# Start-up rework of the K, V and Q projections to chunk-major weights with six open accumulators, plus a paired step for feed-forward up-blocks 6 and 7

A Trainium2 kernel in Tile, reviewed for correctness before it was run.

## The reference

~~~python
import math
import jax, jax.numpy as jnp
from jax import lax
import numpy as np
D_MODEL = 1024
BATCH = 1
SEQ = 512
DEPTH = 1
CHUNK = 64
N_MEM = 256
EPS = 1e-6
NEG_INF = -1e30
N_NORMS = 6
BRANCH_DIM = D_MODEL // 2
N_BRANCH = 3
HEAD_DIM = 64
A_Q_HEADS = BRANCH_DIM // HEAD_DIM
A_KV_HEADS = 2
A_GROUP = A_Q_HEADS // A_KV_HEADS
A_Q_DIM = A_Q_HEADS * HEAD_DIM
A_KV_DIM = A_KV_HEADS * HEAD_DIM
WINDOW = 128
WINDOW_CHUNKS = WINDOW // CHUNK
ATT_BLOCK = 128
SGU_CHUNK = 128
SGU_GROUPS = 4
SGU_DIM = BRANCH_DIM
SGU_GROUP_DIM = SGU_DIM // SGU_GROUPS
POOL_WINDOWS = (2, 4, 8, 16)
POOL_GROUPS = 4
POOL_DIM = BRANCH_DIM
POOL_GROUP_DIM = POOL_DIM // POOL_GROUPS
IN_SIZES = (A_Q_DIM, A_KV_DIM, A_KV_DIM, SGU_DIM, SGU_DIM, POOL_DIM, N_BRANCH * D_MODEL)
IN_DIM = A_Q_DIM + 2 * A_KV_DIM + 2 * SGU_DIM + POOL_DIM + N_BRANCH * D_MODEL
MEM_HEADS = 4
MEM_HEAD_DIM = 128
MEM_DIM = MEM_HEADS * MEM_HEAD_DIM
D_FF = 4 * D_MODEL
kernel_name = "hybrid_gated_parallel_streaming_trunk"
def rmsnorm(x, g):
    xf = x.astype(jnp.float32)
    y = xf * lax.rsqrt(jnp.mean(xf * xf, axis=-1, keepdims=True) + EPS)
    return (y * g.astype(jnp.float32)).astype(x.dtype)
def split_columns(proj):
    parts, start = [], 0
    for size in IN_SIZES:
        parts.append(proj[..., start:start + size])
        start += size
    return parts
def window_sink_attention(q, k, v, sinks):
    B, S, _ = q.shape
    nb = S // ATT_BLOCK
    qb = q.reshape(B, nb, ATT_BLOCK, A_KV_HEADS, A_GROUP, HEAD_DIM)
    def band(t):
        t = t.reshape(B, S, A_KV_HEADS, HEAD_DIM)
        t = jnp.pad(t, ((0, 0), (ATT_BLOCK, 0), (0, 0), (0, 0)))
        t = t.reshape(B, nb + 1, ATT_BLOCK, A_KV_HEADS, HEAD_DIM)
        return jnp.concatenate([t[:, :-1], t[:, 1:]], axis=2)
    kb, vb = band(k), band(v)
    s = jnp.einsum('bnqhgd,bnkhd->bnhgqk', qb, kb).astype(jnp.float32) * (1.0 / math.sqrt(HEAD_DIM))
    blk = jnp.arange(nb)[:, None, None]
    qpos = blk * ATT_BLOCK + jnp.arange(ATT_BLOCK)[None, :, None]
    kpos = (blk - 1) * ATT_BLOCK + jnp.arange(2 * ATT_BLOCK)[None, None, :]
    qc, kc = qpos // CHUNK, kpos // CHUNK
    valid = (kpos >= 0) & (kc <= qc) & (kc >= qc - WINDOW_CHUNKS)
    s = jnp.where(valid[None, :, None, None], s, NEG_INF)
    sink = sinks.astype(jnp.float32).reshape(A_KV_HEADS, A_GROUP)[None, None, :, :, None, None]
    m = jnp.maximum(jnp.max(s, axis=-1, keepdims=True), sink)
    p = jnp.exp(s - m)
    p = p / (jnp.sum(p, axis=-1, keepdims=True) + jnp.exp(sink - m))
    o = jnp.einsum('bnhgqk,bnkhd->bnqhgd', p.astype(v.dtype), vb)
    return o.reshape(B, S, A_Q_DIM)
def spatial_gating(u, v, g_sgu, w_s, b_s):
    B, S, _ = u.shape
    nc = S // SGU_CHUNK
    u = jax.nn.gelu(u)
    v = rmsnorm(jax.nn.gelu(v), g_sgu)
    vb = v.reshape(B, nc, SGU_CHUNK, SGU_GROUPS, SGU_GROUP_DIM)
    pc = jnp.arange(SGU_CHUNK) // CHUNK
    mask = pc[None, :] <= pc[:, None]
    w = jnp.where(mask[None], w_s, 0.0).astype(v.dtype)
    sp = jnp.einsum('gij,bnjgc->bnigc', w, vb) + b_s.T[:, :, None].astype(v.dtype)
    return u * sp.reshape(B, S, SGU_DIM)
def multiscale_pool(c, w_pool, pool_scale):
    B, S, _ = c.shape
    cs = jnp.cumsum(c.astype(jnp.float32), axis=1)
    t = jnp.arange(S)
    outs = []
    for gi, w in enumerate(POOL_WINDOWS):
        cg = cs[..., gi * POOL_GROUP_DIM:(gi + 1) * POOL_GROUP_DIM]
        lag = jnp.pad(cg, ((0, 0), (w, 0), (0, 0)))[:, :S]
        cnt = jnp.minimum(t + 1, w).astype(jnp.float32)[None, :, None]
        outs.append((cg - lag) / cnt)
    pooled = jnp.concatenate(outs, axis=-1).astype(c.dtype) - c
    pooled = pooled.reshape(B, S, POOL_GROUPS, POOL_GROUP_DIM)
    mixed = jnp.einsum('bsgc,gcd->bsgd', pooled, w_pool).reshape(B, S, POOL_DIM)
    return mixed * pool_scale
def memory_attention(h, mem_n, w_q, w_kv, w_o):
    B, S, _ = h.shape
    q = (h @ w_q).reshape(B, S, MEM_HEADS, MEM_HEAD_DIM)
    kv = mem_n @ w_kv
    k = kv[..., :MEM_DIM].reshape(B, N_MEM, MEM_HEADS, MEM_HEAD_DIM)
    v = kv[..., MEM_DIM:].reshape(B, N_MEM, MEM_HEADS, MEM_HEAD_DIM)
    s = jnp.einsum('bshd,bmhd->bhsm', q, k).astype(jnp.float32) * (1.0 / math.sqrt(MEM_HEAD_DIM))
    p = jax.nn.softmax(s, axis=-1).astype(h.dtype)
    o = jnp.einsum('bhsm,bmhd->bshd', p, v).reshape(B, S, MEM_DIM)
    return o @ w_o
def setup_inputs(seed: int = 0) -> dict:
    key = jax.random.key(seed)
    ks = jax.random.split(key, 20)
    f32 = jnp.float32
    def dense(k, shape, fan_in):
        return jax.random.normal(k, shape, f32) * (fan_in ** -0.5)
    return {
        "x": jax.random.normal(ks[0], (BATCH, SEQ, D_MODEL), f32),
        "mem": jax.random.normal(ks[1], (BATCH, N_MEM, D_MODEL), f32),
        "g_norm": 1.0 + 0.1 * jax.random.normal(ks[2], (DEPTH, N_NORMS, D_MODEL), f32),
        "g_mem": 1.0 + 0.1 * jax.random.normal(ks[3], (DEPTH, D_MODEL), f32),
        "w_in": dense(ks[4], (DEPTH, D_MODEL, IN_DIM), D_MODEL),
        "attn_sinks": 0.5 * jax.random.normal(ks[5], (DEPTH, A_Q_HEADS), f32),
        "w_spatial": dense(ks[6], (DEPTH, SGU_GROUPS, SGU_CHUNK, SGU_CHUNK), SGU_CHUNK),
        "b_spatial": 1.0 + 0.1 * jax.random.normal(ks[7], (DEPTH, SGU_GROUPS, SGU_CHUNK), f32),
        "g_sgu": 1.0 + 0.1 * jax.random.normal(ks[8], (DEPTH, SGU_DIM), f32),
        "w_pool": dense(ks[9], (DEPTH, POOL_GROUPS, POOL_GROUP_DIM, POOL_GROUP_DIM), POOL_GROUP_DIM),
        "pool_scale": 1.0 + 0.1 * jax.random.normal(ks[10], (DEPTH, POOL_DIM), f32),
        "w_branch": dense(ks[11], (DEPTH, N_BRANCH, BRANCH_DIM, D_MODEL), BRANCH_DIM),
        "w_out": dense(ks[12], (DEPTH, D_MODEL, D_MODEL), D_MODEL),
        "w_q_mem": dense(ks[13], (DEPTH, D_MODEL, MEM_DIM), D_MODEL),
        "w_kv_mem": dense(ks[14], (DEPTH, D_MODEL, 2 * MEM_DIM), D_MODEL),
        "w_o_mem": dense(ks[15], (DEPTH, MEM_DIM, D_MODEL), MEM_DIM),
        "w_up": dense(ks[16], (DEPTH, D_MODEL, D_FF), D_MODEL),
        "w_down": dense(ks[17], (DEPTH, D_FF, D_MODEL), D_FF),
    }
def reference(x, mem, g_norm, g_mem, w_in, attn_sinks, w_spatial, b_spatial, g_sgu,
              w_pool, pool_scale, w_branch, w_out, w_q_mem, w_kv_mem, w_o_mem, w_up, w_down):
    B, S, _ = x.shape
    for l in range(DEPTH):
        h = rmsnorm(x, g_norm[l, 0])
        q, k, v, su, sv, pc, gate = split_columns(h @ w_in[l])
        ya = window_sink_attention(q, k, v, attn_sinks[l])
        yb = spatial_gating(su, sv, g_sgu[l], w_spatial[l], b_spatial[l])
        yc = multiscale_pool(pc, w_pool[l], pool_scale[l])
        branches = jnp.stack([ya, yb, yc], axis=2)
        proj = jnp.einsum('bsnc,ncd->bsnd', branches, w_branch[l])
        gates = jax.nn.sigmoid(gate.reshape(B, S, N_BRANCH, D_MODEL))
        merged = jnp.sum(gates * proj, axis=2)
        x = x + rmsnorm(merged @ w_out[l], g_norm[l, 1])
        hm = rmsnorm(x, g_norm[l, 2])
        mem_n = rmsnorm(mem, g_mem[l])
        ym = memory_attention(hm, mem_n, w_q_mem[l], w_kv_mem[l], w_o_mem[l])
        x = x + rmsnorm(ym, g_norm[l, 3])
        hf = rmsnorm(x, g_norm[l, 4])
        yf = jnp.square(jax.nn.relu(hf @ w_up[l])) @ w_down[l]
        x = x + rmsnorm(yf, g_norm[l, 5])
    return x
_drawn_inputs = setup_inputs
def setup_inputs(seed=0):
    import zlib
    import numpy as np
    out = dict(_drawn_inputs(seed))
    spreads = {}
    factors = {'attn_sinks': 23.983}
    for name, (base, spread) in spreads.items():
        noise = np.random.default_rng([zlib.crc32(name.encode()), seed]).standard_normal(out[name].shape)
        drawn = base * np.exp(spread * noise) if base else spread * noise
        out[name] = __import__('jax').numpy.asarray(drawn.astype(out[name].dtype))
    for name, factor in factors.items():
        out[name] = (out[name] * factor).astype(out[name].dtype)
    return out
~~~

## The kernel before

This version passed the check below.

Parts that the change does not touch are left out, as marked.

~~~python
import math
from contextlib import ExitStack
import numpy as np
import concourse.bass as bass
import concourse.tile as tile
from concourse import mybir
from concourse._compat import with_exitstack
F32 = mybir.dt.float32
F32R = mybir.dt.float32r
AF = mybir.ActivationFunctionType
ALU = mybir.AluOpType
AX = mybir.AxisListType
P = 128
D = 1024
S = 512
NT = S // P
KD = D // P
HALF = 256
M = 256
EPS = 1e-6
NEG = -8e30
NSLOT, NHALF, NBIG = 27, 9, 8
NRING = 6
WARM = 10
LAG = 2
FILL0 = 2
AHEAD = 4
UPK, UP0 = 4, 5
NPAIR = (2, 4, 4, 4)
FIRST = (0, 4, 12, 20, 28)
T_Q = 0
T_K = T_Q + 4
T_V = T_K + 1
T_SV = T_V + 1
T_SU = T_SV + 4
T_PC = T_SU + 4
T_GATE = T_PC + 4
T_BR = T_GATE + 24
T_OUT = T_BR + 12
T_QM = T_OUT + 8
T_KM = T_QM + 4
T_VM = T_KM + 4
T_OM = T_VM + 4
T_UP = T_OM + 4
T_DN = T_UP + 32
START = (T_K, T_V, T_Q)
N_W = T_DN + 32
C_ID, C_MA, C_M0, C_RC = 0, 128, 384, 640
C_N = 672
V_G, V_GM, V_PS = 0, 48, 56
V_N = 60
@with_exitstack
def trunk(ctx: ExitStack, tc: tile.TileContext, xT, xt0, memT, wst, cst, vec, rows, wsp, wpl, out):
    nc = tc.nc
    tn = ctx.enter_context(tc.tile_pool(name="tn", bufs=1))
    per = ctx.enter_context(tc.tile_pool(name="per", bufs=1))
    wp = ctx.enter_context(tc.tile_pool(name="wp", bufs=1))
    sl = ctx.enter_context(tc.tile_pool(name="sl", bufs=1))
    p1 = ctx.enter_context(tc.tile_pool(name="p1", bufs=1, space=bass.MemoryType.PSUM))
    cp = ctx.enter_context(ExitStack())
    pp = cp.enter_context(tc.tile_pool(name="pp", bufs=7, space=bass.MemoryType.PSUM))
    cs = per.tile([P, C_N], F32, name="cs")
    vc = per.tile([P, 64], F32, name="vc")[:, :V_N]
    ident = cs[:, C_ID:C_ID + P]
    ones = tn.tile([P, 1], F32, name="ones")
    mhalf = tn.tile([P, 4], F32, name="mhalf")
    def slot(name, dt=F32, shape=None):
        return sl.tile(shape or [P, S], dt, name=name, tag="slot", bufs=NSLOT)
    late, extra = [], []
    def half(name):
        return late[1].tile([P, HALF], F32, name=name, tag="half", bufs=NHALF)
    def tiny(name, bufs=3):
        return tn.tile([P, 4], F32, name=name, tag=name, bufs=bufs)
    def pair(name, shape=None):
        return slot(name + "h", F32R, shape), slot(name + "l", F32R, shape)
    def pair_of(pool, name):
        return tuple(pool.tile([P, S], F32R, name=name + z, tag="act", bufs=2 * KD) for z in "hl")
    nbank = [0]
    def bank(name="ps"):
        nbank[0] += 1
        return (pp if nbank[0] % 8 else p1).tile([P, 512], F32, name=name, tag="ps" if nbank[0] % 8 else "t0")
    keep = tc.keep_in_program_order
    def mm(*args, **kw):
        keep(nc.tensor.matmul(*args, **kw))
    def turn(o, i):
        keep(nc.tensor.transpose(o, i, ident))
    wdma = {}
    nparts = [0]
    def parts_of(name, shape=None):
        nparts[0] += 1
        more = nparts[0] % (NRING + len(extra))
        pool, n = (extra[more], 1) if more < len(extra) else (wp, NRING)
        return tuple(pool.tile(shape or [P, 1024], F32R, name=f"w{c}{name}", tag=f"w{c}", bufs=n) for c in ("hi", "lo"))
    nraw = [0]
    def wraw(i):
        nraw[0] += 1
        pool = late[0] if len(extra) > 1 and nraw[0] % 2 else wp
        return pool.tile([P, 1024], F32, name=f"wraw{i}", tag="wraw", bufs=2)
    def wtiles(i):
        return wraw(i), *parts_of(i)
    def wtile(i, fence=()):
        raw, hi, lo = wtiles(i)
        wdma[i] = nc.sync.dma_start(raw, wst[i]).ins
        with ExitStack() as c:
            for ins in fence:
                c.enter_context(tc.issue_after(ins))
            split(hi, lo, raw)
        return hi, lo
    def after(i, dst, src):
        with tc.issue_after(wdma[i]):
            nc.sync.dma_start(dst, src)
    def free(ins):
        return ins
    def split(hi, lo, src, order=free):
        return (order(nc.scalar.copy(hi, src)).ins,
                order(nc.vector.tensor_tensor(lo, src, hi.bitcast(F32), op=ALU.subtract)).ins)
    def split_scaled(hi, lo, src, g, order=free):
        order(nc.scalar.activation(hi, src, AF.Identity, scale=g))
        order(nc.vector.scalar_tensor_tensor(lo, src, g, hi.bitcast(F32), op0=ALU.mult, op1=ALU.subtract))
    def mm3(o, a, b, first, last):
        mm(o, lhsT=a[0], rhs=b[0], start=first, stop=False)
        mm(o, lhsT=a[0], rhs=b[1], start=False, stop=False)
        mm(o, lhsT=a[1], rhs=b[0], start=False, stop=last)
    def blk(w, j, n=P):
        return tuple(z[:, j * n:(j + 1) * n] for z in w)
    def cut(act, lo, hi):
# ... lines 127 to 129 left out
    def gemm(w, act, j0, nk, ps, lo=0, hi=S):
        for k in range(nk):
            mm3(ps, blk(w, j0 + k), cut(act[k], lo, hi), k == 0, k == nk - 1)
    def sqacc(sacc, src, first, n, eng=None, order=free):
        if first:
            order(nc.scalar.activation(sacc, src, AF.Square))
        else:
            sq = half("sq") if n == HALF else slot("sq")
            order(nc.scalar.activation(sq, src, AF.Square))
            order((eng or nc.vector).tensor_tensor(sacc, sacc, sq, op=ALU.add))
    class Rstd:
        def __init__(self, sacc, n, dim=D):
            self.t = n // P
            ps = bank()
            for i in range(self.t):
                mm(ps[:, i:i + 1], lhsT=sacc[:, i * P:(i + 1) * P], rhs=ones, start=True, stop=True)
            ms, self.rs = tiny("ms"), tiny("rs", 4)
            nc.vector.tensor_scalar(ms[:, :self.t], ps[:, :self.t], 1.0 / dim, EPS, op0=ALU.mult, op1=ALU.add)
            nc.gpsimd.tensor_tensor(self.rs[:, :self.t], ms[:, :self.t], mhalf[:, :self.t], op=ALU.pow)
        def spread(self):
            ps = bank()
            for i in range(self.t):
                mm(ps[:, i * P:(i + 1) * P], lhsT=self.rs[:, i:i + 1].broadcast_to([P, P]), rhs=ident,
                   start=True, stop=True)
            return ps[:, :self.t * P]
        def copied(self):
            n = self.t * P
            t = half("rb") if n == HALF else slot("rb")
            self.end = nc.vector.tensor_copy(t, self.spread()).ins
            return t
    with ExitStack() as c1:
        a = c1.enter_context(tc.tile_pool(name="a", bufs=1))
        def whole(name, dt=F32, shape=None):
            return a.tile(shape or [P, 4, HALF], dt, name=name, tag="s", bufs=8)
        rows2 = [a.tile([P, 2, S], F32, name=f"xr{i}", tag="wq", bufs=4) for i in range(4)]
        prob = {0: whole("s0")}
        warm, ps = slot("warm"), bank()
        nc.vector.memset(warm[:, :P], 0.0)
        nc.vector.memset(ones, 1.0)
        nc.vector.memset(mhalf, -0.5)
        for _ in range(WARM):
            mm(ps[:, :P], lhsT=warm[:, :P], rhs=warm[:, :P], start=True, stop=True)
        x0 = [slot(f"x0_{k}") for k in range(KD)]
        xg = [pair(f"xg{k}") for k in range(KD)]
        sink = tn.tile([P, 8], F32, name="sink")
        raw = {i: wtiles(START[i]) for i in range(3)}
        order = [("x", 0), ("w", 0, 0, 256), ("w", 1, 0, 256), ("x", 1), ("x", 2), ("w", 0, 256, 512), ("w", 1, 256, 512),
                 ("x", 3), ("w", 0, 512, 1024), ("w", 1, 512, 1024), ("x", 4), ("x", 5), ("x", 6), ("x", 7)]
        nc.sync.dma_start(vc, vec)
        for o in order:
            if o[0] == "x":
                (nc.sync if o[1] else nc.scalar).dma_start(x0[o[1]], xT[o[1] * P:(o[1] + 1) * P, :])
            else:
                nc.sync.dma_start(raw[o[1]][0][:, o[2]:o[3]], wst[START[o[1]], :, o[2]:o[3]])
        nc.scalar.activation(warm[:, P:2 * P], warm[:, :P], AF.Identity)
        nc.sync.dma_start(raw[2][0], wst[START[2]])
        nc.sync.dma_start(cs, cst)
        nc.sync.dma_start(sink, rows[0:1, 0:8].broadcast_to([P, 8]))
        for o in order:
            if o[0] == "x":
                split_scaled(*xg[o[1]], x0[o[1]], vc[:, V_G + o[1]:V_G + o[1] + 1], keep)
            else:
                c = slice(o[2], o[3])
                r, h, l = raw[o[1]]
                split(h[:, c], l[:, c], r[:, c], keep)
        sacc = slot("sacc")
        for k in range(KD):
            if k == 3:
                split(*raw[2][1:], raw[2][0], keep)
            sqacc(sacc, x0[k], k == 0, S, order=keep)
        def block(i, w=None, fence=()):
            ps = bank()
            gemm(w or wtile(i, fence), xg, 0, KD, ps)
            return ps
        def scaled(ps, name):
            t = slot(name)
            nc.vector.tensor_tensor(t, ps, rb0, op=ALU.mult)
            return t
        pk, pv = bank(), bank()
        for k in range(KD):
            for ps, w in ((pk, raw[0][1:]), (pv, raw[1][1:])):
                mm3(ps, blk(w, k), xg[k], k == 0, k == KD - 1)
        pq = [block(T_Q, raw[2][1:])]
        r0 = Rstd(sacc, S)
        pq.append(block(T_Q + 1))
        rb0 = r0.copied()
        vs = scaled(pv, "vs")
        def slot1(name, dt=F32, shape=None):
            return a.tile(shape or [P, S], dt, name=name, tag="slot1", bufs=4)
        kk = slot1("kh", F32R), slot1("kl", F32R)
        split(*kk, scaled(pk, "ks"))
        vh, vl = (slot1(z, F32R, [P, NT, P]) for z in ("vh", "vl"))
        q = []
        for b in range(4):
            if b > 1:
                pq.append(block(T_Q + b))
            q.append(pair(f"q{b}"))
            qend = split(*q[b], scaled(pq[b], f"qs{b}"))
        def quad(name, dt=F32R):
            return a.tile([P, 4, S], dt, name=name, tag="y", bufs=4)
        yah, yal = quad("yah"), quad("yal")
        nsink = tn.tile([P, 8], F32, name="nsink")
        with tc.issue_after(r0.end):
            nc.vector.tensor_scalar_mul(nsink, sink, -1.0)
        units = [(n, h) for n in range(NT) for h in range(2)]
        ptr, exps, ends, stats, maxed = {}, [], {}, {}, {}
        raws = {}
        def products(n):
            ks = max(n - 1, 0) * P
            ps = {(h, bp): bank() for bp in range(2) for h in range(2)}
            for b in range(4):
                for x, y, z in ((0, 0, 0), (0, 1, 1), (1, 0, 2)):
                    for h in range(2):
                        r = slice(h * 64, (h + 1) * 64)
                        mm(ps[h, b // 2][:, b % 2 * 256:(b % 2 + 1) * 256], lhsT=q[b][x][r, n * P:(n + 1) * P],
                           rhs=kk[y][r, ks:ks + 256], start=z == 0, stop=z == 2)
            for h in range(2):
                raws[2 * n + h] = [ps[h, bp] for bp in range(2)]
        def scores(i):
            n, h = units[i]
            mo = C_MA if n else C_M0
            mask = cs[:, mo:mo + 256].unsqueeze(1).broadcast_to([P, 2, 256])
            if i:
# ... lines 253 to 261 left out
            for b in range(4):
                z = prob[i][:, b, :]
                nc.scalar.activation(z, z, AF.Exp, bias=ng[:, b:b + 1], scale=0.125, accum_out=den[:, b:b + 1])
            exps.append(nc.scalar.activation(es, es, AF.Exp).ins)
            stats[i] = es, den, rd
        def normalised(i):
# ... lines 268 to 273 left out
        def turned(i):
            n, h = units[i]
            ptr[i] = tuple(whole(f"t{i}{z}", F32R, [P, 2, S]) for z in "hl")
            for kb in range(2 if n else 1):
                pt = bank()
                for b in range(4):
                    turn(pt[:, b * P:(b + 1) * P], prob[i][:, b, kb * P:(kb + 1) * P])
                with tc.high_priority():
                    ends[i] = split(*(z[:, kb, :] for z in ptr[i]), pt)
        def mixed(i):
            n, h = units[i]
            r = slice(h * 64, (h + 1) * 64)
            ks = max(n - 1, 0)
            po = bank()
            nb = 2 if n else 1
            for kb in range(nb):
                mm3(po, (vh[:, ks + kb, :], vl[:, ks + kb, :]), tuple(z[:, kb, :] for z in ptr[i]), kb == 0, kb == nb - 1)
            po4 = po[r].rearrange("p (b i) -> p b i", b=4)
            split(yah[r, :, n * P:(n + 1) * P], yal[r, :, n * P:(n + 1) * P], po4)
        def fence(j):
            i = j - FILL0 - AHEAD
            if i >= 0:
                return exps[min(i, len(exps) - 1)], maxed[min(i, len(exps) - 1)]
            return qend if j > 1 else (r0.end,)
        ssv = tn.tile([P, NT], F32, name="ssv")
        vn, wsv = [], []
        def vgate(t):
            if not wsv:
                wsv.extend(wtile(T_SV + i, fence(8 + i)) for i in range(4))
            ps = bank()
            for k in range(KD):
                mm3(ps, cut(xg[k], t * P, (t + 1) * P), blk(wsv[k // 2], k % 2, 512), k == 0, k == KD - 1)
            vn.append(ps)
        def vgelu(t):
            gv = slot1(f"gv{t}")
            nc.scalar.activation(gv, vn[t], AF.Gelu_apprx_tanh, scale=r0.rs[:, t:t + 1])
            nc.scalar.activation(slot("sq"), gv, AF.Square, accum_out=ssv[:, t:t + 1])
            vn[t] = gv
        c, u = quad("c", F32), quad("u", F32)
        def into(z, g, i, j):
            nc.vector.tensor_tensor(z[:, g, :], block(i, None, fence(j)), rb0, op=ALU.mult)
        def window(g):
            w = 2 << g
# ... lines 317 to 329 left out
        for i in range(len(units) + LAG):
# ... lines 331 to 342 left out
            if i == 0:
                pt = bank()
                for n in range(NT):
                    turn(pt[:, n * P:(n + 1) * P], vs[:, n * P:(n + 1) * P])
                split(vh, vl, pt.rearrange("p (n c) -> p n c", n=NT))
            if i >= LAG:
                mixed(i - LAG)
            if 5 <= i < 9:
                window(i - 5)
            if i == 5:
                for j in range(4):
                    after(T_SU + 3, rows2[j], xT[2 * j * P:2 * (j + 1) * P, :].rearrange("(j p) s -> p j s", p=P))
        with tc.issue_after(exps[-1]):
            for t in range(NT):
# ... lines 357 to 360 left out
        wsT, wpool = slot("wsT", F32, [P, 4, P]), slot("wpool", F32, [P, 4, P])
        after(T_SV, gsg, rows[0:1, 520:1032].broadcast_to([P, 512]))
        after(T_SV, wsT, wsp)
        after(T_SV, bsp.rearrange("p g i -> p (g i)"), rows[0:1, 8:520].broadcast_to([P, 512]))
        after(T_SV, wpool, wpl)
        nc.gpsimd.memset(wsT[64:128, :, 0:64], 0.0)
        msv, rsv = tiny("msv", 1), tiny("rsv", 1)
# ... lines 368 to 378 left out
        ncr = tn.tile([P, NT], F32, name="nrs")
        nc.vector.tensor_scalar_mul(ncr, r0.rs, -1.0)
        xs = {i: tuple(whole(f"x{i}{z}", F32R) for z in "hl") for i in (5, 7, 6, 3)}
        def quarters(j):
            lo, hi = rows2[j], rows2[2 + j]
            with tc.issue_after(exps[-1]):
                for i in range(2):
                    for r, k in ((lo, 2 * j + i), (hi, 4 + 2 * j + i)):
                        nc.scalar.activation(r[:, i, :], r[:, i, :], AF.Identity, scale=vc[:, V_G + k:V_G + k + 1])
            a0, a1, b0, b1 = lo[:, :, :HALF], lo[:, :, HALF:], hi[:, :, :HALF], hi[:, :, HALF:]
            def cast(i, src, sign=None):
                h, l = (z[:, 2 * j:2 * j + 2, :] for z in xs[i])
                if sign:
                    split_scaled(h, l, src, sign)
                else:
                    split(h, l, src)
            sub(b1, b1, a1)
            cast(5, b1)
# ... lines 397 to 402 left out
        def block_of(i, j, tb):
            t = slice(tb * P, (tb + 1) * P)
            if i in xs:
                return tuple(z[:, j, t] for z in xs[i])
            hf, k = {1: (0, j), 2: (0, 4 + j), 4: (1, 4 + j)}[i]
            return tuple(z[:, hf * HALF + tb * P:hf * HALF + (tb + 1) * P] for z in xg[k])
        wq, sg, acc, pss = {}, {}, {}, {}
        def quarter(n, ab, of="wq"):
            got = []
            for pp in range(2):
                t = (a.tile([P, 1024], F32, name=f"wq{ab}", tag="wq", bufs=4) if of == "wq" else wraw(f"q{ab}"))
                nc.sync.dma_start(t, wst[T_GATE + 8 * n + 2 * ab + pp])
                got.append(t)
            return got
        def gathered(n):
            wq[0], wq[1] = quarter(n, 0), quarter(n, 1)
        def plus(q, n, ab):
            for pp in range(2):
                nc.gpsimd.dma_start(q[pp], wst[T_GATE + 8 * n + 2 * ab + pp], accum_op=ALU.add)
        def gready(n, i):
            if i == 1:
# ... lines 424 to 428 left out
            if i == 2:
                src = wq[2] = quarter(n, 2, "raw")
            if i == 6:
                src = wq[0]
# ... lines 433 to 438 left out
            if i == 3:
                src = quarter(n, 3, "raw")
            ws = []
            for pp in range(2):
                w = parts_of(f"g{i}")
                split(*w, src[pp])
                ws.append(w)
            if i == 5:
                plus(wq[0], n, 3)
# ... lines 448 to 451 left out
        GROUP = {1: "y", 6: "y", 7: "y", 4: "y", 5: "z", 3: "z", 2: "x"}
        AT = {1: (0, 0), 2: (0, 0), 6: (0, 1), 3: (0, 1), 7: (1, 1), 4: (1, 0)}
        def gproduct(n, i, ws):
            for tb in range(2):
                g = GROUP[i]
                if i in (1, 5, 2):
                    pss[g, tb] = bank()
                ps = pss[g, tb]
                for j in range(4):
                    x1, w1 = block_of(i, j, tb), cut(ws[j // 2], j % 2 * 512, j % 2 * 512 + 512)
                    for z, (p1, q1) in enumerate(((0, 0), (0, 1), (1, 0))):
                        mm(ps, lhsT=x1[p1], rhs=w1[q1], start=i in (1, 5, 2) and j == 0 and z == 0,
                           stop=j == 3 and z == 2, skip_group_check=i not in (1, 5, 2))
                if i == 5:
                    continue
                hf, cc = AT[i]
                t = 2 * hf + tb
                if i in (1, 6, 7, 4):
                    sg[t, cc] = (slot1 if cc == hf else slot)(f"g{t}{cc}")
                z = sg[t, cc]
                if i in (1, 6, 7):
# ... lines 473 to 533 left out
        G = [1, 5, 2, 6, 7, 4, 3]
# ... lines 535 to 572 left out
    late.append(ctx.enter_context(tc.tile_pool(name="late", bufs=1)))
# ... lines 574 to 607 left out
    with ExitStack() as c2:
        m = c2.enter_context(tc.tile_pool(name="m", bufs=1))
        late.append(m)
        def big(name, dt=F32, shape=None):
            return m.tile(shape or [P, 4, HALF], dt, name=name, tag="big", bufs=NBIG)
# ... lines 613 to 681 left out
        rsc = [tn.tile([P, NT], F32, name=f"rsc{i}") for i in range(2)]
# ... lines 683 to 686 left out
        def act(name, shape=None, dt=F32R):
            return m.tile(shape or [P, S], dt, name=name, tag="act", bufs=2 * KD)
# ... lines 689 to 777 left out
    with ExitStack() as c3:
        f = c3.enter_context(tc.tile_pool(name="f", bufs=1))
        dr = c3.enter_context(tc.tile_pool(name="dr", bufs=1, space=bass.MemoryType.DRAM))
# ... lines 781 to 785 left out
        def block_of(i):
            r = i // 2
            if r not in rel:
                rel[r] = f.tile([P, 2, S], F32, name=f"r{r}", tag="r", bufs=5)
# ... lines 790 to 794 left out
        def whole(name):
            return f.tile([P, 1024], F32, name=name, tag="q", bufs=4)
# ... lines 797 to 824 left out
        def held(name):
            return pools.get(name, pools.get("")).tile([P, 512], F32, name=name, tag=name)
# ... lines 827 to 831 left out
        pools[""] = c3.enter_context(tc.tile_pool(name="p3", bufs=1, space=bass.MemoryType.PSUM))
        extra.append(f)
        xd = dr.tile([S, D], F32, name="xd")
# ... lines 835 to 837 left out
        rq, rq32 = (tn.tile([P, NT], F32, name=z) for z in ("rq", "rq32"))
# ... lines 839 to 847 left out
        def quarters():
# ... lines 849 to 853 left out
            def room(name, tag, bufs):
                return f.tile([P, 4, HALF], F32, name=name, tag=tag, bufs=bufs)
            def new(i):
                h, l = (f.tile([P, 4, HALF], F32R, name=f"xs{i}{z}", tag="xs", bufs=6) for z in "hl")
                xs[i] = [(h[:, j, :], l[:, j, :]) for j in range(4)]
                return h, l
            def shift(i):
                f.tile([P, 16], F32, name=f"shift{i}", tag=f"shift{i}", bufs=1)
# ... lines 862 to 878 left out
        def two_ready(i):
            w0, w1 = (wraw(T_UP + i + j) for j in range(2))
            for j, w in enumerate((w0, w1)):
                nc.sync.dma_start(w, wst[T_UP + i + j])
            l, r = slice(0, 512), slice(512, 1024)
            got = {}
            def cast(src, *ps):
                for n, p in enumerate(ps):
                    got[p] = cut(part, 512 * (p in (2, 6, 3)), 512 * (p in (2, 6, 3)) + 512)
                at = 512 * (ps[0] == 6)
                split(*(cut(part, at, at + src.shape[-1])), src)
            part = parts_of("u1")
            cast(w0, 1, 2)
            add(w0[:, l], w0[:, l], w1[:, l])
            part = parts_of("u5")
            cast(w0[:, l], 5)
            add(w1[:, l], w1[:, l], w1[:, r])
            add(w0[:, l], w0[:, l], w1[:, r])
            cast(w0[:, l], 6)
            part = parts_of("u7")
            cast(w1, 7, 3)
            add(w0[:, r], w0[:, l], w0[:, r])
            part = parts_of("u4")
            cast(w0[:, r], 4)
            return got
        def two(i, ws):
# ... lines 905 to 909 left out
            def one(p, ps):
                first = p in (1, 2, 5)
                for k in range(4):
                    w1, a1 = blk(ws[p], k), xa[p][k]
                    for n, (q1, q2) in enumerate(((0, 0), (0, 1), (1, 0))):
                        mm(ps, lhsT=w1[q1], rhs=a1[q2], start=first and k == 0 and n == 0, stop=k == 3 and n == 2,
                           skip_group_check=not first)
            one(1, y)
            nc.scalar.copy(c11, y)
# ... lines 919 to 942 left out
        def parts(g, src, name):
            act = parts_of(f"a{name}", [P, 4, HALF])
            for j, z in enumerate(src):
                hi, lo = (z[:, 2 * j:2 * j + 2, :] for z in act)
                if name == 6:
                    split_scaled(hi, lo, z, -1.0)
                else:
                    split(hi, lo, z)
            return act
        def ready(g, i):
            def new(name):
                t = f.tile([P, 4, HALF], F32, name=name, tag="s", bufs=2)
# ... lines 955 to 959 left out
            def plus(ab, of):
                for q, i in zip(qs[g, ab], tiles_of(g, of)):
                    nc.gpsimd.dma_start(q, wst[i], accum_op=ALU.add)
            a0, a1 = halves(g, 0)
            if i == 1:
# ... lines 965 to 987 left out
            for q in qs[g, second]:
                w = parts_of(f"b{i}")
                split(*w, q)
                ws.append(w)
            if i in (1, 5, 6):
                plus((0, 0), {1: (0, 1), 5: (1, 1), 6: (1, 0)}[i])
            return act, ws
        BANKS = {1: "y", 7: "y", 6: "y", 4: "y", 5: "z", 3: "z", 2: "y"}
        ADDED = {1: ((0, 0, 1),), 6: ((0, 1, -1),), 7: ((1, 1, -1),), 4: ((1, 0, 1),),
                 5: ((1, 1, -1),), 3: ((0, 1, -1),), 2: ((0, 0, 1),)}
        banks = {}
        def product(g, i, act, ws, between=None):
            for tb in range(2):
# ... lines 1001 to 1005 left out
                for j in range(NPAIR[g]):
                    if between and tb and not j:
                        between[0]()
                    w1, w2 = tuple(z[:, j, tb * P:(tb + 1) * P] for z in act), cut(ws[j // 2], j % 2 * 512, j % 2 * 512 + 512)
                    for n, (q1, q2) in enumerate(((0, 0), (0, 1), (1, 0))):
                        mm(ps, lhsT=w1[q1], rhs=w2[q2], start=new and j == 0 and n == 0,
                           stop=j == NPAIR[g] - 1 and n == 2, skip_group_check=not new)
                for hf, c, sign in ADDED[i]:
                    if (hf, c, tb) not in acc:
                        acc[hf, c, tb] = slot(f"c{hf}{c}{tb}")
                        nc.scalar.activation(acc[hf, c, tb], ps, AF.Identity, scale=float(sign))
                    else:
                        (add if sign > 0 else sub)(acc[hf, c, tb], acc[hf, c, tb], ps)
            if between:
                between[1]()
        xt, gy, eh = {}, [], []
        def down(act, ws):
            finish = None
            for t in range(NT):
                hf, tb = divmod(t, 2)
                got, last = [], t == NT - 1
                order = keep if t >= NT - 2 else free
                for lo, hi in ((0, 512), (512, 896), (896, 1024)) if last else ((0, 512), (512, 1024)):
                    n, c = hi - lo, lo // 512
                    ps = held(("v0", "v1", "y0", "y1", "z0", "z1", "t0", "t1", "v0")[2 * t + len(got)])[:, :n]
                    for j in range(4):
                        mm3(ps, cut(act[j], t * P, (t + 1) * P), cut(ws[j], lo, hi), j == 0, j == 3)
                    yv = acc[hf, c, tb][:, lo - 512 * c:hi - 512 * c]
                    if hi == D:
                        gain(t, got[0], order)
                    order(nc.vector.tensor_tensor(yv, yv, ps, op=ALU.add))
                    s2 = tiny("s2")[:, 0:1]
                    nc.scalar.activation(slot("sq")[:, :n], yv, AF.Square, scale=rq32[:, t:t + 1], accum_out=s2)
                    got.append((lo, hi, yv, slot("yg")[:, :n], s2))
                    if finish and lo == 0:
                        finish()
                finish = ended(t, got, order)
            finish()
        def gain(t, part, order):
            lo, hi, yv, yg, _ = part
            c = lo // 512
            order(nc.vector.scalar_tensor_tensor(yg, yv, rq[:, t:t + 1], gy[c][:, lo - 512 * c:hi - 512 * c],
                                                 op0=ALU.mult, op1=ALU.mult))
        def ended(t, got, order):
            rs, ms = tiny("rst", 2)[:, 0:1], tiny("m2")[:, 0:1]
            order(nc.vector.scalar_tensor_tensor(ms, got[0][4], EPS, got[1][4], op0=ALU.add, op1=ALU.add))
            gain(t, got[1], order)
            if len(got) > 2:
                m2, ms = ms, tiny("m2")[:, 0:1]
                order(nc.vector.tensor_tensor(ms, got[2][4], m2, op=ALU.add))
            nc.gpsimd.tensor_tensor(rs, ms, mhalf[:, 0:1], op=ALU.pow)
            if len(got) > 2:
                gain(t, got[2], order)
            def finish():
                for lo, hi, yv, yg, _ in got:
                    order(nc.vector.scalar_tensor_tensor(yv, yg, rs, xt[t][:, lo:hi], op0=ALU.mult, op1=ALU.add))
                    if hi % 512 == 0:
                        hf, tb = divmod(t, 2)
                        nc.sync.dma_start(out[t * P:(t + 1) * P, hi - 512:hi], acc[hf, hi // 512 - 1, tb])
            return finish
        steps = [("M", 0, 1), ("U", 5), ("M", 0, 5), ("U", 6), ("M", 0, 6), ("U", 7), ("M", 0, 7), ("M", 0, 3)]
        for g in range(1, 4):
            u = FIRST[g] + 4
            steps += [("V", u), ("M", g - 1, 4), ("M", g - 1, 2), ("V", u + 2), ("M", g, 1), ("V", u + 4), ("M", g, 5), ("V", u + 6),
                      ("M", g, 6), ("M", g, 7), ("M", g, 3)]
        steps += [("M", 3, 4), ("M", 3, 2)]
        steps += [("D",)]
        def prepare(st):
            if st[0] == "U":
                return wtile(T_UP + st[1])
            if st[0] == "V":
                return two_ready(st[1])
            if st[0] == "D":
                gy.extend(slot(f"gy{c}") for c in range(2))
                for c in range(2):
                    nc.sync.dma_start(gy[c], rows[0:1, 1032 + c * 512:1032 + (c + 1) * 512].broadcast_to([P, 512]))
                ws = [wtile(T_DN + FIRST[4] + j) for j in range(4)]
                for t in range(NT):
                    xt[t] = whole(f"xt{t}")
                    nc.sync.dma_start(xt[t], xd[t * P:(t + 1) * P, :])
                return ws
            if st[0] == "M":
# ... lines 1088 to 1093 left out
        for n in range(2):
            got[n] = prepare(steps[n])
        fifth = quarters()
        for n, st in enumerate(steps):
            if st[0] == "U":
                up(st[1], got.pop(n))
                if all(z[0] != "U" for z in steps[n + 1:]):
                    fifth()
            elif st[0] == "V":
                rest = two(st[1], got.pop(n))
            elif st[0] == "M":
                product(st[1], st[2], *got.pop(n), rest)
                if rest and steps[n - 1][1] >= FIRST[4]:
                    for j in range(2):
                        i = steps[n - 1][1] + j
                        eh.append(pair(f"e{i}"))
                        split(*eh[-1], rel[i // 2][:, j, :])
                rest = None
            else:
                down(eh, got.pop(n))
            if n + 2 < len(steps):
                got[n + 2] = prepare(steps[n + 2])
def _stationary(w, cols):
    k = w.shape[0] // P
    return [np.ascontiguousarray(w[:, c].reshape(k, P, P).transpose(1, 0, 2)).reshape(P, k * P) for c in cols]
def _stream(w_in, w_branch, w_out, w_q_mem, w_kv_mem, w_o_mem, w_up, w_down):
    r = np.arange
    blocks = lambda o, n: [r(o + i * P, o + (i + 1) * P) for i in range(n)]
    heads = [np.concatenate([r(b * 64, b * 64 + 64), r((4 + b) * 64, (4 + b) * 64 + 64)]) for b in range(4)]
    moving = lambda w: [np.ascontiguousarray(w[2 * i * P:2 * (i + 1) * P].reshape(2, P, 512).transpose(1, 0, 2))
                        .reshape(P, 1024) for i in range(4)]
    two = lambda w, k, c: np.concatenate([w[(k + j) * P:(k + j + 1) * P, c * 512:(c + 1) * 512] for j in range(2)], axis=1)
    t = _stationary(w_in, heads + blocks(512, 2))
    t += moving(w_in[:, 1280:1792])
    t += _stationary(w_in, blocks(768, 4))
    t += _stationary(w_in, blocks(1792, 4))
    for n in range(3):
        w = w_in[:, 2304 + n * D:2304 + (n + 1) * D]
        t += [two(w, 4 * a + 2 * p, c) for a in range(2) for c in range(2) for p in range(2)]
    for n in range(3):
        wb = w_branch[n]
        if n == 0:
            wb = wb[np.concatenate(heads)]
        t += [two(wb, 2 * p, c) for c in range(2) for p in range(2)]
    t += [two(w_out, 2 * p, c) for c in range(2) for p in range(4)]
    t += _stationary(w_q_mem, blocks(0, 4))
    t += _stationary(w_kv_mem, blocks(0, 4))
    t += moving(w_kv_mem[:, 512:])
    t += [two(w_o_mem, 2 * p, c) for c in range(2) for p in range(2)]
    t += _stationary(w_up, blocks(0, 32))
    t += [two(w_down, FIRST[g] + NPAIR[g] * a + 2 * p, c) for g in range(4) for a in range(2) for c in range(2)
          for p in range(NPAIR[g] // 2)]
    t += [w_down[i * P:(i + 1) * P] for i in range(FIRST[4], 32)]
    return np.stack(t)
def _constants():
    c = np.zeros((P, C_N), np.float32)
    c[:, C_ID:C_ID + P] = np.eye(P)
    q = np.arange(P)[:, None] // 64
    k = np.arange(256)[None, :] // 64
    c[:, C_MA:C_MA + 256] = np.where((k <= q + 2) & (k >= q), 0.0, NEG)
    c[:, C_M0:C_M0 + 256] = np.where(k <= q, 0.0, NEG)
    c[:, C_RC:C_RC + 16] = 1.0 / (np.arange(16) + 1.0)
    return c
def kernel(**inputs):
    import concourse.bacc as bacc
    from concourse.bass_utils import run_bass_kernel_spmd
    v = {k: np.asarray(a) for k, a in inputs.items()}
    cols = lambda a: a.reshape(-1, P).T
    w = {k: v[k][0] for k in ("w_in", "w_branch", "w_out", "w_q_mem", "w_kv_mem", "w_o_mem", "w_up", "w_down")}
    arrays = {
        "xT": np.ascontiguousarray(v["x"][0].T),
        "xt0": np.ascontiguousarray(v["x"][0]),
        "memT": np.ascontiguousarray(v["mem"][0].T),
        "wst": _stream(**w),
        "cst": _constants(),
        "vec": np.ascontiguousarray(np.concatenate(
            [cols(v["g_norm"][0]), cols(v["g_mem"][0]), cols(v["pool_scale"][0])], axis=1)),
        "rows": np.concatenate([v["attn_sinks"][0], v["b_spatial"][0].reshape(-1), v["g_sgu"][0],
                                v["g_norm"][0, 5], v["g_norm"][0, 1], v["g_norm"][0, 3]])[None, :],
        "wsp": np.ascontiguousarray(v["w_spatial"][0].transpose(2, 0, 1)),
        "wpl": np.ascontiguousarray(v["w_pool"][0].transpose(1, 0, 2)),
    }
    nc = bacc.Bacc("TRN2", target_bir_lowering=False, num_devices=1)
    args = [nc.dram_tensor(k, a.shape, mybir.dt.from_np(a.dtype), kind="ExternalInput").ap()
            for k, a in arrays.items()]
    args.append(nc.dram_tensor("out", (S, D), F32, kind="ExternalOutput").ap())
    with tile.TileContext(nc) as tc:
        trunk(tc, *args)
    r = run_bass_kernel_spmd(nc, [arrays], core_ids=[0])
    return r.results[0]["out"][None]
~~~

## The change

The K, V and Q weights are packed as `wkvq[k]`, so each 128-row chunk of the model dimension arrives with its `x0[k]`. Six PSUM accumulators then consume every chunk as it lands, instead of waiting for whole column blocks. The norm statistic and its broadcast are folded in before the last two chunks to hide their latency. In the feed-forward part, up-blocks 6 and 7 move from two plain steps to the seven-product pair step already used from block 8 on.

~~~diff
--- before.py
+++ after.py
@@ -21,18 +21,16 @@
 NEG = -8e30
 NSLOT, NHALF, NBIG = 27, 9, 8
 NRING = 6
 WARM = 10
+NKVQ = 6
 LAG = 2
 FILL0 = 2
 AHEAD = 4
 UPK, UP0 = 4, 5
 NPAIR = (2, 4, 4, 4)
 FIRST = (0, 4, 12, 20, 28)
-T_Q = 0
-T_K = T_Q + 4
-T_V = T_K + 1
-T_SV = T_V + 1
+T_SV = 0
 T_SU = T_SV + 4
 T_PC = T_SU + 4
 T_GATE = T_PC + 4
 T_BR = T_GATE + 24
@@ -42,16 +40,15 @@
 T_VM = T_KM + 4
 T_OM = T_VM + 4
 T_UP = T_OM + 4
 T_DN = T_UP + 32
-START = (T_K, T_V, T_Q)
 N_W = T_DN + 32
 C_ID, C_MA, C_M0, C_RC = 0, 128, 384, 640
 C_N = 672
 V_G, V_GM, V_PS = 0, 48, 56
 V_N = 60
 @with_exitstack
-def trunk(ctx: ExitStack, tc: tile.TileContext, xT, xt0, memT, wst, cst, vec, rows, wsp, wpl, out):
+def trunk(ctx: ExitStack, tc: tile.TileContext, wkvq, xT, xt0, memT, wst, cst, vec, rows, wsp, wpl, out):
     nc = tc.nc
     tn = ctx.enter_context(tc.tile_pool(name="tn", bufs=1))
     per = ctx.enter_context(tc.tile_pool(name="per", bufs=1))
     wp = ctx.enter_context(tc.tile_pool(name="wp", bufs=1))
@@ -171,61 +168,55 @@
             mm(ps[:, :P], lhsT=warm[:, :P], rhs=warm[:, :P], start=True, stop=True)
         x0 = [slot(f"x0_{k}") for k in range(KD)]
         xg = [pair(f"xg{k}") for k in range(KD)]
         sink = tn.tile([P, 8], F32, name="sink")
-        raw = {i: wtiles(START[i]) for i in range(3)}
-        order = [("x", 0), ("w", 0, 0, 256), ("w", 1, 0, 256), ("x", 1), ("x", 2), ("w", 0, 256, 512), ("w", 1, 256, 512),
-                 ("x", 3), ("w", 0, 512, 1024), ("w", 1, 512, 1024), ("x", 4), ("x", 5), ("x", 6), ("x", 7)]
+        raw = [(a.tile([P, 4 * S], F32, name=f"rawk{k}", tag="y", bufs=4) if 1 < k < 6 else wraw(f"k{k}"), *parts_of(f"k{k}"))
+               for k in range(KD)]
+        pieces = [(0, 256), (256, 768)]
         nc.sync.dma_start(vc, vec)
-        for o in order:
-            if o[0] == "x":
-                (nc.sync if o[1] else nc.scalar).dma_start(x0[o[1]], xT[o[1] * P:(o[1] + 1) * P, :])
-            else:
-                nc.sync.dma_start(raw[o[1]][0][:, o[2]:o[3]], wst[START[o[1]], :, o[2]:o[3]])
+        for k in range(KD):
+            (nc.sync if k else nc.scalar).dma_start(x0[k], xT[k * P:(k + 1) * P, :])
+            for lo, hi in pieces if not k else [(0, NKVQ * P)]:
+                nc.sync.dma_start(raw[k][0][:, lo:hi], wkvq[k, :, lo:hi])
         nc.scalar.activation(warm[:, P:2 * P], warm[:, :P], AF.Identity)
-        nc.sync.dma_start(raw[2][0], wst[START[2]])
         nc.sync.dma_start(cs, cst)
         nc.sync.dma_start(sink, rows[0:1, 0:8].broadcast_to([P, 8]))
-        for o in order:
-            if o[0] == "x":
-                split_scaled(*xg[o[1]], x0[o[1]], vc[:, V_G + o[1]:V_G + o[1] + 1], keep)
-            else:
-                c = slice(o[2], o[3])
-                r, h, l = raw[o[1]]
-                split(h[:, c], l[:, c], r[:, c], keep)
         sacc = slot("sacc")
         for k in range(KD):
-            if k == 3:
-                split(*raw[2][1:], raw[2][0], keep)
-            sqacc(sacc, x0[k], k == 0, S, order=keep)
+            split_scaled(*xg[k], x0[k], vc[:, V_G + k:V_G + k + 1], keep)
+            for lo, hi in pieces if not k else [(0, NKVQ * P)]:
+                r, h, l = (z[:, lo:hi] for z in raw[k])
+                split(h, l, r, keep)
+            if k:
+                sqacc(sacc, x0[k - 1], k == 1, S, order=keep)
+        sqacc(sacc, x0[KD - 1], False, S, order=keep)
         def block(i, w=None, fence=()):
             ps = bank()
             gemm(w or wtile(i, fence), xg, 0, KD, ps)
             return ps
         def scaled(ps, name):
             t = slot(name)
             nc.vector.tensor_tensor(t, ps, rb0, op=ALU.mult)
             return t
-        pk, pv = bank(), bank()
+        pkvq = [bank() for _ in range(NKVQ)]
         for k in range(KD):
-            for ps, w in ((pk, raw[0][1:]), (pv, raw[1][1:])):
-                mm3(ps, blk(w, k), xg[k], k == 0, k == KD - 1)
-        pq = [block(T_Q, raw[2][1:])]
-        r0 = Rstd(sacc, S)
-        pq.append(block(T_Q + 1))
-        rb0 = r0.copied()
-        vs = scaled(pv, "vs")
+            if k == KD - 2:
+                r0 = Rstd(sacc, S)
+            if k == KD - 1:
+                rb0 = r0.copied()
+            for b, ps in enumerate(pkvq):
+                mm3(ps, blk(raw[k][1:], b), xg[k], k == 0, k == KD - 1)
+        pk, pv, pq = pkvq[0], pkvq[1], pkvq[2:]
         def slot1(name, dt=F32, shape=None):
             return a.tile(shape or [P, S], dt, name=name, tag="slot1", bufs=4)
         kk = slot1("kh", F32R), slot1("kl", F32R)
         split(*kk, scaled(pk, "ks"))
         vh, vl = (slot1(z, F32R, [P, NT, P]) for z in ("vh", "vl"))
         q = []
         for b in range(4):
-            if b > 1:
-                pq.append(block(T_Q + b))
             q.append(pair(f"q{b}"))
             qend = split(*q[b], scaled(pq[b], f"qs{b}"))
+        vs = scaled(pv, "vs")
         def quad(name, dt=F32R):
             return a.tile([P, 4, S], dt, name=name, tag="y", bufs=4)
         yah, yal = quad("yah"), quad("yal")
         nsink = tn.tile([P, 8], F32, name="nsink")
@@ -293,9 +284,9 @@
         def fence(j):
             i = j - FILL0 - AHEAD
             if i >= 0:
                 return exps[min(i, len(exps) - 1)], maxed[min(i, len(exps) - 1)]
-            return qend if j > 1 else (r0.end,)
+            return qend if j > 1 else ()
         ssv = tn.tile([P, NT], F32, name="ssv")
         vn, wsv = [], []
         def vgate(t):
             if not wsv:
@@ -1062,9 +1053,9 @@
                     if hi % 512 == 0:
                         hf, tb = divmod(t, 2)
                         nc.sync.dma_start(out[t * P:(t + 1) * P, hi - 512:hi], acc[hf, hi // 512 - 1, tb])
             return finish
-        steps = [("M", 0, 1), ("U", 5), ("M", 0, 5), ("U", 6), ("M", 0, 6), ("U", 7), ("M", 0, 7), ("M", 0, 3)]
+        steps = [("M", 0, 1), ("U", 5), ("M", 0, 5), ("V", 6), ("M", 0, 6), ("M", 0, 7), ("M", 0, 3)]
         for g in range(1, 4):
             u = FIRST[g] + 4
             steps += [("V", u), ("M", g - 1, 4), ("M", g - 1, 2), ("V", u + 2), ("M", g, 1), ("V", u + 4), ("M", g, 5), ("V", u + 6),
                       ("M", g, 6), ("M", g, 7), ("M", g, 3)]
@@ -1122,10 +1113,9 @@
     heads = [np.concatenate([r(b * 64, b * 64 + 64), r((4 + b) * 64, (4 + b) * 64 + 64)]) for b in range(4)]
     moving = lambda w: [np.ascontiguousarray(w[2 * i * P:2 * (i + 1) * P].reshape(2, P, 512).transpose(1, 0, 2))
                         .reshape(P, 1024) for i in range(4)]
     two = lambda w, k, c: np.concatenate([w[(k + j) * P:(k + j + 1) * P, c * 512:(c + 1) * 512] for j in range(2)], axis=1)
-    t = _stationary(w_in, heads + blocks(512, 2))
-    t += moving(w_in[:, 1280:1792])
+    t = moving(w_in[:, 1280:1792])
     t += _stationary(w_in, blocks(768, 4))
     t += _stationary(w_in, blocks(1792, 4))
     for n in range(3):
         w = w_in[:, 2304 + n * D:2304 + (n + 1) * D]
@@ -1144,8 +1134,12 @@
     t += [two(w_down, FIRST[g] + NPAIR[g] * a + 2 * p, c) for g in range(4) for a in range(2) for c in range(2)
           for p in range(NPAIR[g] // 2)]
     t += [w_down[i * P:(i + 1) * P] for i in range(FIRST[4], 32)]
     return np.stack(t)
+def _first(w_in):
+    r = np.arange
+    heads = [np.concatenate([r(b * 64, b * 64 + 64), r((4 + b) * 64, (4 + b) * 64 + 64)]) for b in range(4)]
+    return np.ascontiguousarray(w_in[:, np.concatenate([r(512, 768)] + heads)]).reshape(KD, P, NKVQ * P)
 def _constants():
     c = np.zeros((P, C_N), np.float32)
     c[:, C_ID:C_ID + P] = np.eye(P)
     q = np.arange(P)[:, None] // 64
@@ -1160,8 +1154,9 @@
     v = {k: np.asarray(a) for k, a in inputs.items()}
     cols = lambda a: a.reshape(-1, P).T
     w = {k: v[k][0] for k in ("w_in", "w_branch", "w_out", "w_q_mem", "w_kv_mem", "w_o_mem", "w_up", "w_down")}
     arrays = {
+        "wkvq": _first(w["w_in"]),
         "xT": np.ascontiguousarray(v["x"][0].T),
         "xt0": np.ascontiguousarray(v["x"][0]),
         "memT": np.ascontiguousarray(v["mem"][0].T),
         "wst": _stream(**w),
~~~

## The check

The check is the build for the chip, then a run in the instruction-level simulator with its race detector on. The run must end, and the outputs must be finite and agree with the reference within bounds. The ways it can end:

A. it passes
B. a data race: two accesses to the same memory (SBUF, PSUM or DRAM) that nothing orders, a PSUM bank conflict among them
C. a semaphore race: a wait that different increments can meet, or an increment or clear that is not ordered with a wait and can change what the wait sees
D. deadlock or hang: instructions wait on each other for ever, whether the build finds the cycle, the simulator stops, or the run times out
E. NaN or inf turns up in an output or on the way
F. wrong values: finite, but they differ from the reference by more than the check allows
G. a read of memory that was never written or still holds another tile's data, or an access out of bounds
H. the build refuses the kernel: no space, an operand or instruction that the hardware rules do not allow, or a check of the builder such as low-precision accumulation
I. the chip stops the program with an error

## The review, before the run

**PSUM at the start.** The six groups in `pkvq` stay open across all eight chunks. The Trainium skill's PSUM page says a starting matmul clears the written-bits of its whole bank in the quadrants written, so each group needs its own bank. `bank()` gives call 1 to the warm-up, 2 to 7 to `pkvq`, 8 (`p1`, tag `t0`) to `Rstd`, and 9 to the spread. Pool `pp` has seven slots, and call 9 reuses the warm-up's, which only the warm-up matmuls touch. The old code also made nine calls here, so the later `nbank[0] % 8` phase is unchanged. `start` is set only at k = 0 and `stop` only at k = 7.

**Weight ring.** Eight `parts_of` pairs share `NRING = 6` slots. The splits of chunks 6 and 7 therefore wait for the matmuls of chunks 0 and 1, which stand later in the code. Those matmuls need only earlier splits. `Rstd` stands after chunk 5 on the PE and waits for the last `sqacc`. That waits for the split of chunk 7, hence for chunk 1's matmuls, already issued. There is no cycle if `keep_in_program_order` orders each engine separately. A single chain over all engines would deadlock here; the per-engine wording of `issue_after` makes that unlikely.

**Raw tiles and DMA order.** Chunks 0, 1, 6 and 7 use `wraw` (two slots). Chunks 2 to 5 borrow the four `"y"` slots, each 2048 floats, the same size as `quad`. The load of `raw[6]` waits for the split of `raw[0]`. `x0[7]` is coded after that load, and tag order puts it before `xg[0]`. So `x0[7]`'s DMA must overtake the blocked one. It is ready and of another tag, so reordering permits this. This is the place that deserves the least trust. `yah`, `yal`, `c` and `u` take the `"y"` slots after the raw splits release them.

**Slots.** The start needs warm 1, `x0` 8, `xg` 16 and `sacc` 1, which is 26 of 27, plus a rotating `sq`; each `x0[k-1]` frees as the loop advances. Later `xg` 16, `rb` 1, `q` 8, `vs` 1 and one transient make 27. Moving `vs` last does not raise the peak.

**Reads.** Only columns 0:768 of raw tiles and parts are written, and `blk(raw[k][1:], b)` with b up to 5 reads no further. The two pieces of chunk 0 cover 0:256 and 256:768.

**Layout.** `_first` gives K at 512:640, V at 640:768, then the four head pairs, matching `pkvq[0]`, `pkvq[1]` and `pkvq[2:]`. Six tiles leave `_stream` and `T_SV` becomes 0, so every later offset moves by six consistently. No visible use treats index 0 as false. `wkvq` comes first both in `arrays` and in the signature.

**Statistic.** `sqacc` runs at k = 1..7 on `x0[0..6]`, then on `x0[7]`: all eight squares, initialised at k = 1. `r0.end` is set by `copied()` before `nsink` uses it. The empty fence for j ≤ 1 removes only a scheduling edge; data and slot dependencies remain.

**Pair step.** `("V", 6)` loads blocks 6 and 7 and is followed by an `M` step, which consumes `rest`. Block 6 is even, so the result falls in `rel[3]`. V between M5 and M6 already occurs in groups 1 to 3. `fifth()` now runs after `U5`, the last plain step, before V6 is prepared or run; preparation of M(1,1) comes much later. The pair takes four parts instead of two, still consumed in code order. Parts of `quarters` and `two` are not shown, so their slot use is inferred from the same pattern working from block 8 on.

**Numerics.** K, V and Q keep the three-product split. Blocks 6 and 7 take the same arithmetic as blocks 8 to 31.

Chances: A 81%, B 1%, C 1%, D 9%, E 1%, F 3%, G 2%, H 2%, I 0%.

Forecast: A

## The result

The version passed the check. It also gave the right result on a Trainium2 chip.

## Why

The version passed in the simulator and on a chip, so the orderings below hold. No run of an altered version is shown, so every variant described here is argued from the code and was not run.

**Six open accumulators.** `pkvq = [bank() for _ in range(NKVQ)]` takes calls 2 to 7 of `bank()`. Call 1 is the warm-up, call 8 (`Rstd`) goes to `p1`, and call 9 (the spread) returns to `pp`. `pp` has seven slots, six of them held past the k = 7 matmuls, which stand after the spread on the PE. The spread therefore needs the warm-up's slot, which nothing but the warm-up matmuls used. Each product is 512 fp32 wide and fills a bank, so each `k == 0` start clears only its own group's bits. By the Trainium skill's PSUM page, a later group's start in the same bank and quadrants would clear the bits of a group still open there, whose partial sum would then be lost without an error.

**Weight ring.** Eight `parts_of` pairs share six slots. In code order the split of chunk 6 (waiter) stands before the matmuls of chunk 0 (holder). Those matmuls need only splits that are earlier still, so they do not wait for the split of chunk 6. `Rstd` stands on the PE after chunk 5. It waits for the last `sqacc`, which follows the split of chunk 7 on ScalarE. That split waits for chunk 1's matmuls, already ahead on the PE. With `if k == KD - 2` changed to k = 1, `Rstd` would stand ahead of the matmuls it indirectly waits for, and the ring would lock.

The pass also decides a point about `keep`. If it chained all engines in one code order, chunk 0's matmuls would have to follow the split of chunk 6, which waits for them. The kernel could not have been built.

**Loads.** In code order come the load of `raw[6]`, the load of `x0[7]`, the split into `xg[0]` and the split of `raw[0]`. The load of `raw[6]` waits for the split of `raw[0]`, which holds one of two `wraw` slots. The split of `raw[0]` is kept behind the split into `xg[0]`. That split must take its slot after `x0[7]`, since both have the tag `slot`. The start is free of a cycle only because the `x0[7]` load is ready and may pass the blocked one. Had `x0[7]` needed a slot that the blocked work held, the circle would have closed.

**Borrowed slots.** Chunks 2 to 5 use the four `"y"` slots before `yah`, `yal`, `c` and `u` exist, at the same size. Tile orders the later writes behind the raw splits.

**Layout.** `_first` lays out K, V and four head pairs, in the order of `pkvq[0]`, `pkvq[1]` and `pkvq[2:]`. Six tiles leave `_stream`, and `T_SV = 0` moves every later index by six. Moving the offsets without removing the tiles would make the later loads fetch the wrong tiles; removing the tiles without moving the offsets would send the last loads past the end of `wst`.

**Pair step.** `fifth()` runs after the last `"U"`, now `("U", 5)`. That is before `("V", 6)` is prepared, because preparation looks two steps ahead and follows it in the loop. A plain `("U", 7)` left after `("V", 6)` would have moved `fifth()` behind the pair.

**Ring phase.** The start takes eight parts where it took six, and the pair four where two plain blocks took two. `nparts` thus enters later code at another phase. Any `NRING + len(extra)` consecutive calls still use each extra once and `wp` six times, so the depth in steady state is unchanged. `nraw` falls by two, which keeps its parity.

Not settled: `up` and parts of `two` and `quarters` are left out, so their safety rests on the pass. Whether the change is faster is not shown.

## On a chip

The Trainium skill's PSUM page says data and written-bits persist from the previous kernel. In the code each `pkvq` group begins with `k == 0` as its start, so it does not depend on that state. The chip run gave the right result, which agrees with this for that run but says nothing of speed.

## The review in hindsight

The review was right, and two steps decided it. One was the ring argument: `Rstd` waits "for the split of chunk 7, hence for chunk 1's matmuls, already issued". The other was naming the `x0[7]` load as the place of least trust and closing it with "It is ready and of another tag, so reordering permits this." Both follow the rules on slots and the code order, and the pass agrees with them.

Its doubt about `keep_in_program_order` was fair: the text of the kernel does not say whether the order is per engine, and the pass settled it.

One real gap: it counted the phase of `nbank` but not of `nparts` and `nraw`, whose counts the change shifts (that of `nraw` by two, which keeps its parity). `nparts` gains two at the start and two more at the pair step, and `parts_of` chooses the pool and its number of slots by `nparts[0] % (NRING + len(extra))`. The shift is harmless in steady state, as a count shows, but the review did not make that count.

## What to carry to other kernels

When a loop is turned so that all accumulators stay open, count the banks from the first allocation on, and check that anything allocated in mid-loop gets a slot whose holder does not stand later on the same engine. When more tiles are produced than a ring holds, find for each waiting write the reader that frees its slot, and see that no earlier instruction on the reader's engine depends on that write. Check also every shared counter that picks a pool or a bank, since a change at the start shifts its phase for all later code.
